# A change to a kernel

A Trainium2 kernel in raw Bass. Each change is traced through the code before it is run; then its result is given, and at the end why.

## The inputs

From the reference program:

~~~python
D_MODEL = 1024
BATCH = 1
SEQ = 512
DEPTH = 1
DEC_BATCH = 1
DEC_SEQ = 2048
PAST_LEN = 128
GRID_W = 64
GLA_HEADS = 4
GLA_DK = 64
GLA_DV = 128
GLA_LOWRANK = 16
GLA_TAU = 16.0
GLA_CHUNK = 64
NA_HEADS = 8
NA_DH = 64
NA_WIN_R = 8
NA_WIN_C = 16
NA_QBLOCK_C = 16
NA_BAND_C = 32
MIX_W = GLA_HEADS * GLA_DV + NA_HEADS * NA_DH
D_FF = 2816
CONV_W = 3
LN_EPS = 1e-5
RMS_EPS = 1e-6
DEEPNORM_ALPHA = (2.0 * DEPTH) ** 0.25
DEEPNORM_BETA = (8.0 * DEPTH) ** -0.25
IN_SIZES = (GLA_HEADS * GLA_DK, GLA_HEADS * GLA_DK, GLA_HEADS * GLA_DV, GLA_HEADS * GLA_DV,
            2 * GLA_LOWRANK, NA_HEADS * NA_DH, NA_HEADS * NA_DH, NA_HEADS * NA_DH)
IN_W = sum(IN_SIZES)
kernel_name = 'hymba_gla_natten_deepnorm_encoder'
_drawn_inputs = setup_inputs
def setup_inputs(seed: int = 0) -> dict:
    key = jax.random.key(seed)
    ks = jax.random.split(key, 24)
    nrm = lambda k, shape, scale: jax.random.normal(k, shape, jnp.float32) * scale
    gain = lambda k, shape: 1.0 + 0.02 * jax.random.normal(k, shape, jnp.float32)
    return {
        'x_prompt': nrm(ks[0], (BATCH, SEQ, D_MODEL), 1.0),
        'x_sample': nrm(ks[1], (DEC_BATCH, DEC_SEQ, D_MODEL), 1.0),
        'ln_in_g': gain(ks[2], (D_MODEL,)),
        'ln_in_b': nrm(ks[3], (D_MODEL,), 0.02),
        'w_in': nrm(ks[4], (DEPTH, D_MODEL, IN_W), D_MODEL ** -0.5),
        'gla_gate_w_fwd': nrm(ks[5], (DEPTH, GLA_LOWRANK, GLA_HEADS * GLA_DK), GLA_LOWRANK ** -0.5),
        'gla_gate_b_fwd': nrm(ks[6], (DEPTH, GLA_HEADS * GLA_DK), 0.1),
        'gla_gate_w_bwd': nrm(ks[7], (DEPTH, GLA_LOWRANK, GLA_HEADS * GLA_DK), GLA_LOWRANK ** -0.5),
        'gla_gate_b_bwd': nrm(ks[8], (DEPTH, GLA_HEADS * GLA_DK), 0.1),
        'gla_norm_g': gain(ks[9], (DEPTH, GLA_DV)),
        'na_rpb': nrm(ks[10], (DEPTH, NA_HEADS, 2 * NA_WIN_R - 1, 2 * NA_WIN_C - 1), 0.1),
        'w_out': nrm(ks[11], (DEPTH, MIX_W, D_MODEL), DEEPNORM_BETA * MIX_W ** -0.5),
        'ln1_g': gain(ks[12], (DEPTH, D_MODEL)),
        'ln1_b': nrm(ks[13], (DEPTH, D_MODEL), 0.02),
        'w_up': nrm(ks[14], (DEPTH, D_MODEL, 2 * D_FF), D_MODEL ** -0.5),
        'conv_w': nrm(ks[15], (DEPTH, CONV_W, 2 * D_FF), CONV_W ** -0.5),
        'conv_b': nrm(ks[16], (DEPTH, 2 * D_FF), 0.02),
        'w_down': nrm(ks[17], (DEPTH, D_FF, D_MODEL), DEEPNORM_BETA * D_FF ** -0.5),
        'ln2_g': gain(ks[18], (DEPTH, D_MODEL)),
        'ln2_b': nrm(ks[19], (DEPTH, D_MODEL), 0.02),
    }
def setup_inputs(seed=0):
    import zlib
    import numpy as np
    out = dict(_drawn_inputs(seed))
    spreads = {}
    factors = {'gla_gate_w_fwd': 3.559,
     'gla_gate_b_fwd': 8.0,
     'gla_gate_w_bwd': 3.74,
     'gla_gate_b_bwd': 8.0,
     'gla_norm_g': 8.0,
     'na_rpb': 8.0,
     'ln1_g': 2.77,
     'conv_b': 6.759,
     'ln2_g': 8.43,
     'ln2_b': 8.253,
     'ln1_b': 6.307}
    for name, (base, spread) in spreads.items():
        noise = np.random.default_rng([zlib.crc32(name.encode()), seed]).standard_normal(out[name].shape)
        drawn = base * np.exp(spread * noise) if base else spread * noise
        out[name] = __import__('jax').numpy.asarray(drawn.astype(out[name].dtype))
    for name, factor in factors.items():
        out[name] = (out[name] * factor).astype(out[name].dtype)
    return out
~~~

## The kernel

This version passes the check below. Parts that the changes do not touch are left out, as marked.

~~~python
from contextlib import ExitStack
import concourse.bass as bass
from concourse import mybir
import numpy as np
ALU = mybir.AluOpType
ACT = mybir.ActivationFunctionType
F32 = mybir.dt.float32
F32R = mybir.dt.float32r
I32 = mybir.dt.int32
AX_X = mybir.AxisListType.X
P = 128
D = 1024
KC = D // P
T_PROMPT, T_SAMPLE = 512, 2048
TOK = T_PROMPT + T_SAMPLE
BLK = 512
NBLK = TOK // BLK
TPB = BLK // P
NT = TOK // P
GLA_H, DK, DV, LOWRANK, TAU, CHUNK = 4, 64, 128, 16, 16.0, 64
# ... lines 21 to 29 left out
UNITS = 4
def by_blocks(eng, n, body):
    with eng.Fori(0, n - 1) as b:
# ... lines 33 to 36 left out
def hold(eng, sem, value):
    eng.wait_ge(sem, value)
    eng.nop(nofuse=True)
# ... lines 40 to 44 left out
class Store:
# ... lines 46 to 48 left out
    def sb(self, name, shape, dt=F32):
        return self.ctx.enter_context(self.nc.sbuf_tensor(f"{self.stage}_{name}", shape, dt))
    def ps(self, name, shape, dt=F32):
        return self.ctx.enter_context(self.nc.psum_tensor(f"{self.stage}_{name}", shape, dt))
    def sem(self, name):
        if self.cleared:
            return self.nc.alloc_semaphore(name=f"{self.stage}_{name}")
        self.sems.append(self.ctx.enter_context(self.nc.semaphore(f"{self.stage}_{name}")))
        return self.sems[-1]
    def pool_dma_sem(self, name):
        return self.ctx.enter_context(self.nc.semaphore(f"{self.stage}_{name}"))
    def start(self):
        with self.nc.Block() as block:
            @block.sync
            def _(sp):
                for sem in self.sems:
                    sp.sem_inc(sem, START)
NPASS = 4
PER_PASS = NBLK * KC
NSTEP = NPASS * PER_PASS
QK, VG01, VG23, NV = range(NPASS)
VG_BLOCKS = range(VG01 * NBLK, NV * NBLK)
VG_W = 2 * P
XRING, WRING, RAWS, TILES = 6, 10, 3, 8
TURN_AHEAD, LOAD_AHEAD = 3, 5
# ... lines 74 to 90 stand in the diff
        return [s + by for s in steps]
    def before(steps, n):
        return sum(s < n for s in steps)
    def upto(steps, n):
        return sum(s <= n for s in steps)
# ... lines 96 to 117 stand in the diff
        st = Store(nc, ctx, "front", cleared=True)
        ident = st.sb("ident", [P, P])
        xr = st.sb("xr", [P, XRING, 2, BLK], F32R)
        w = st.sb("w", [P, WRING, 2, BLK], F32R)
        raw = st.sb("raw", [P, RAWS, BLK])
        region = st.sb("region", [P, TILES, D])
        flat = region[:].rearrange("p t d -> p (t d)")
        gains = st.sb("gains", [P, 2, D])
        lr_raw, lrw = st.sb("lr_raw", [P, KC, 2 * LOWRANK]), st.sb("lrw", [P, KC, 4 * LOWRANK], F32R)
        out_lr = st.sb("out_lr", [4 * LOWRANK, BLK])
        out = st.sb("out", [P, UNITS, BLK])
        reset = st.sb("reset", [P, BLK])
        stats, agg = st.sb("stats", [P, TILES, 2, 6]), st.sb("agg", [P, TILES, 2])
        std, rstd = (st.sb(n, [P, TILES]) for n in ("std", "rstd"))
        eps, rms_eps = st.sb("eps", [P, 1]), st.sb("rms_eps", [P, 1])
        wg, bg = st.sb("wg", [4 * LOWRANK, GLA_H, P]), st.sb("bg", [P, GLA_H])
# ... lines 134 to 163 left out
        turned, x_hi, x_lo = st.sem("turned"), st.sem("x_hi"), st.sem("x_lo")
        xt_stored = [st.sem(f"xt_stored_{i}") for i in range(XRING)]
        xt_in = [st.sem(f"xt_in_{i}") for i in range(XRING)]
        w_in = [st.sem(f"w_in_{i}") for i in range(RAWS)]
        w_hi, w_lo = st.sem("w_hi"), st.sem("w_lo")
        lrw_hi, lrw_lo = st.sem("lrw_hi"), st.sem("lrw_lo")
        stepped, acc_done = st.sem("stepped"), st.sem("acc_done")
        copied = [st.sem(f"copied_{u}") for u in range(UNITS)]
        gated, gate_gained = st.sem("gated"), st.sem("gate_gained")
        out_stored = [st.sem(f"out_stored_{u}") for u in range(UNITS)]
        lr_done, lr_copied, lr_stored = st.sem("lr_done"), st.sem("lr_copied"), st.sem("lr_stored")
        lr_in, qk_in, v_in = ([st.sem(f"{n}_{i}") for i in range(2)] for n in ("lr_in", "qk_in", "v_in"))
        z_done, z_copied, soft_step = st.sem("z_done"), st.sem("z_copied"), st.sem("soft_step")
        la_done, cum_done, rest_done = st.sem("la_done"), st.sem("cum_done"), st.sem("rest_done")
        exp_done = st.sem("exp_done")
# ... lines 179 to 185 stand in the diff
        a_done, a_masked, o_done = st.sem("a_done"), st.sem("a_masked"), st.sem("o_done")
        squared, o_rooted, o_inverted, normed = (st.sem(n) for n in ("squared", "o_rooted", "o_inverted", "normed"))
        o_turned, o_hi, o_lo = st.sem("o_turned"), st.sem("o_hi"), st.sem("o_lo")
        mix_stored = [st.sem(f"mix_stored_{i}") for i in range(2)]
        block = ctx.enter_context(nc.Block())
        NIN, NOUT = len(ins), len(outs)
        LAST_OUT = max(out_step) + 10
        STEPS = max(NSTEP + TAIL, LAST_OUT + 1)
        def need(eng, sem, value):
            if value > 0:
# ... lines 196 to 203 stand in the diff
        def w_place_free(eng, m):
            if m >= WRING:
                p, kc = divmod(m - WRING, KC)
                eng.wait_ge(stepped, p * PER_PASS + PER_PASS - KC + kc + 1)
        def splits_at(n):
            return [m for m in range(NPASS * KC) if max(split_step(m), -1) == n]
        def is_kc(n, kc):
            return 0 <= n < NSTEP and n % KC == kc
        def ready_tile(eng, T):
            eng.wait_ge(gained, 2 * (T + 1))
        def lanes(direction):
            return slice(0, DK) if direction == 0 else slice(DK, P)
        def tok_rows(b, t):
            return slice(b * BLK + t * P, b * BLK + (t + 1) * P)
        def cols(b):
            return slice(b * BLK, (b + 1) * BLK)
        @block.sync
        def _(sp):
# ... lines 222 to 225 left out
                sp.dma_start(region[:, T % TILES, :], x[T * P:(T + 1) * P, :]).then_inc(x_in[T % TILES], 16)
            def store_xln(T):
                ready_tile(sp, T)
                sp.dma_start(xln[T * P:(T + 1) * P, :], region[:, T % TILES, :]).then_inc(xln_stored[T % TILES], 16)
            def load_w(m):
                if m >= RAWS:
                    sp.wait_ge(w_lo, m - RAWS + 1)
                sp.dma_start(raw[:, m % RAWS, :], w_pass[m // KC, m % KC]).then_inc(w_in[m % RAWS], 16)
            def store_xt(m):
                sp.wait_ge(x_lo, m + 1)
                sp.dma_start(xt_s[m // KC, m % KC], xr[:, m % XRING].bitcast(F32)).then_inc(xt_stored[m % XRING], 16)
            def load_xt(n):
                m = n % PER_PASS
                if n - XRING < PER_PASS:
                    sp.wait_ge(xt_stored[(n - XRING) % XRING], 16 * ((n - XRING) // XRING + 1))
# ... lines 241 to 249 stand in the diff
                        sp.wait_ge(copied[u], blk + 1)
                        sp.dma_start(tok_v[tok_rows(b, u), pair], out[:, u, 0:VG_W]).then_inc(out_stored[u], 16)
                    for u in range(UNITS):
                        sp.wait_ge(gate_gained, VG_BLOCKS.index(blk) * UNITS + u + 1)
                        sp.dma_start(tok_g[tok_rows(b, u), pair], out[:, u, VG_W:]).then_inc(out_stored[u], 16)
                    return
                for u in range(UNITS):
                    sp.wait_ge(copied[u], blk + 1)
                    dst = qk_s[u, :, cols(b)] if p == QK else tok_nv[tok_rows(b, u), :]
                    sp.dma_start(dst, out[:, u, :]).then_inc(out_stored[u], 16)
            def copy_bias(a, side):
                src = rpb_pad[side::2, ROWS_U - 1 - a:ROWS_U - 1 - a + BIAS_ROWS, :].rearrange("h (o r) x -> h o (r x)", o=1)
# ... lines 262 to 269 stand in the diff
            def load_lr(i):
                b = ins[i][1]
                if i >= 2:
                    sp.wait_ge(z_done, i - 1)
                sp.wait_ge(lr_stored, 16 * (b + 1))
                sp.dma_start(lr[:, i % 2, :], lr_s[:, cols(b)]).then_inc(lr_in[i % 2], 16)
            def load_qk(i):
                h, b = ins[i]
                if i >= 2:
                    sp.wait_ge(k_end_done, i - 1)
                    sp.wait_ge(k_in_done, i - 1)
                    sp.wait_ge(q_in_done, i - 1)
                sp.wait_ge(out_stored[h], 16 * (QK * NBLK + b + 1))
                for d in range(2):
                    sp.dma_start(k[lanes(d), i % 2, :], qk_s[h, DK:P, cols(b)]).then_inc(qk_in[i % 2], 16)
# ... lines 285 to 287 left out
            def load_v(i):
                h, b = ins[i]
# ... lines 290 to 293 left out
            def store_kq(i):
                h, b = ins[i]
# ... lines 296 to 298 left out
            def load_out(j):
                h, b = outs[j]
                i = in_no[h, b]
                if j >= 2:
                    sp.wait_ge(o_done, j - 1)
# ... lines 304 to 312 left out
            def store_mix(j):
                h, b = outs[j]
# ... lines 315 to 334 left out
            for n in range(STEPS):
# ... lines 336 to 348 left out
                    if b + 1 < NBLK and kc in (5, 6):
                        for t in (2 * (kc - 5), 2 * (kc - 5) + 1):
                            store_xln((b + 1) * TPB + t)
                    if b + 2 < NBLK and kc in (5, 6):
                        for t in (2 * (kc - 5), 2 * (kc - 5) + 1):
                            load_x((b + 2) * TPB + t)
                if n and n % KC == 0 and n <= NSTEP:
                    store_out(n // KC - 1)
                    if n <= PER_PASS:
                        store_lr(n // KC - 1)
                for i in at(shifted(in_step, -3), n):
                    load_lr(i)
                for i in at(in_step, n):
                    load_qk(i)
                for i in at(shifted(in_step, 4), n):
# ... lines 364 to 372 stand in the diff
            for u in range(UNITS):
                sp.wait_ge(out_stored[u], 16 * stored_by(NPASS * NBLK))
            sp.wait_ge(rep_done, 32 * ROWS_U)
            for i in range(TILES):
                sp.wait_ge(xln_stored[i], 16 * len(range(i, NT, TILES)))
            for i in range(2):
                sp.wait_ge(mix_stored[i], 32 * len(range(i, NOUT, 2)))
        @block.gpsimd
        def _(pool):
            def gain_gate(blk, u):
                tile = out[:, u, VG_W:].rearrange("p (h d) -> p h d", d=DV)
                wide = norm_gain[:].rearrange("p (h d) -> p h d", h=1).to_broadcast([P, 2, DV])
                pool.wait_ge(gated, VG_BLOCKS.index(blk) * UNITS + u + 1)
                pool.tensor_tensor(tile, tile, wide, ALU.mult).then_inc(gate_gained, 1)
            def scale_keys(i):
# ... lines 388 to 393 left out
            for n in range(STEPS):
                p, b, kc = n // PER_PASS, n % PER_PASS // KC, n % KC
                if p in (VG01, VG23) and kc == KC - 1:
# ... lines 397 to 401 left out
        def _(act):
# ... lines 403 to 413 left out
            def slice_hi(m):
                act.wait_ge(turned, m + 1)
                if m >= XRING:
                    act.wait_ge(stepped, m - XRING + 1)
                    act.wait_ge(xt_stored[m % XRING], 16 * (m // XRING))
                act.activation(xr[:, m % XRING, 0, :], bank[:, m % 2, :], ACT.Copy).then_inc(x_hi, 1)
            def evict(n, u):
                blk = n // KC
                if u < UNITS - 1:
                    act.wait_ge(acc_done, blk * (UNITS - 1) + u + 1)
                else:
                    act.wait_ge(stepped, n + 1)
                need(act, out_stored[u], 16 * stored_by(blk))
                if blk in VG_BLOCKS:
# ... lines 428 to 431 left out
                act.wait_ge(lr_done, b + 1)
                need(act, lr_stored, 16 * b)
                act.activation(out_lr[:], bank[0:4 * LOWRANK, 2, :], ACT.Copy).then_inc(lr_copied, 1)
            def softplus(i):
                h, s = ins[i][0], i % 2
                act.wait_ge(z_done, i + 1)
                need(act, k_turned, i - 1)
                act.activation(z[:, s, :], ps_z, ACT.Identity, bias=bg[:, h:h + 1]).then_inc(z_copied, 1)
                act.wait_ge(z_copied, i + 1)
                need(act, q_in_done, i - 1)
                act.activation(e[:, s, :], z[:, s, :], ACT.Abs).then_inc(soft_step, 1)
                act.wait_ge(soft_step, 3 * i + 1)
                act.activation(e[:, s, :], e[:, s, :], ACT.Exp, scale=-1.0).then_inc(soft_step, 1)
                act.wait_ge(soft_step, 3 * i + 2)
                act.activation(e[:, s, :], e[:, s, :], ACT.Ln, bias=1.0).then_inc(soft_step, 1)
# ... lines 447 to 455 stand in the diff
                               scale=1.0 / TAU).then_inc(exp_done, 1)
                act.activation(decay[DK:P, h % 2, chunks], e[DK:P, s, 0::CHUNK], ACT.Exp,
                               scale=1.0 / TAU).then_inc(exp_done, 1)
                need(act, kq_stored[s], 16 * (i // 2))
                act.activation(kq[:, s, 0, :], e[:, s, :], ACT.Exp, scale=-1.0 / TAU).then_inc(exp_done, 1)
                act.activation(kq[:, s, 1, :], e[:, s, :], ACT.Exp, scale=1.0 / TAU).then_inc(exp_done, 1)
            def copy_keys(i):
                act.wait_ge(k_turned, i + 1)
                if i >= 2:
                    act.wait_ge(u_done, 2 * (i - 1))
# ... lines 466 to 473 stand in the diff
                    act.wait_ge(u_done, 2 * i + half + 1)
                    first = b * CPB + half + 1
                    count = GT - 1 if half and first - 1 + CPB - 2 in [c1 - 1 for _, c1 in SEQS] else GT
                    act.activation(state[h % 2][0:DK, first:first + 2 * count - 1:2, :],
                                   ps_u[0:DK, half, 0:count * DV].rearrange("p (t d) -> p t d", d=DV),
                                   ACT.Copy).then_inc(u_fwd, 1)
            def squares(j):
                act.wait_ge(o_done, j + 1)
                need(act, o_inverted, j)
                for t in range(GT):
                    ins_ = act.activation(square[:, t, :], ps_o[:, t * DV:(t + 1) * DV], ACT.Square,
                                          accum_out=ss[:, t:t + 1])
                ins_.then_inc(squared, 1)
                act.wait_ge(squared, j + 1)
                need(act, normed, j)
# ... lines 489 to 497 left out
            for n in range(-1, STEPS):
# ... lines 499 to 520 left out
                for i in at(copy_at, n):
# ... lines 522 to 528 left out
                for j in at(hi_at, n):
                    out_hi(j)
                for j in at(root_at, n):
                    squares(j)
        @block.vector
        def _(dve):
# ... lines 535 to 560 left out
            def slice_lo(m):
                dve.wait_ge(x_hi, m + 1)
                dve.tensor_tensor(xr[:, m % XRING, 1, :], bank[:, m % 2, :], xr[:, m % XRING, 0, :].bitcast(F32),
                                  ALU.subtract).then_inc(x_lo, 1)
            def evict(n, u):
                blk = n // KC
                if blk in VG_BLOCKS:
                    dve.wait_ge(gated, VG_BLOCKS.index(blk) * UNITS + u + 1)
                else:
                    dve.wait_ge(acc_done, blk * (UNITS - 1) + u + 1)
                need(dve, out_stored[u], 16 * stored_by(blk))
                width = VG_W if blk in VG_BLOCKS else BLK
                dve.tensor_copy(out[:, u, 0:width], acc[:, u, 0:width]).then_inc(copied[u], 1)
            def cumulate(i):
# ... lines 575 to 580 left out
                dve.tensor_tensor_scan(e[DK:P, s, ::-1], reset[DK:P, :], z[DK:P, s, ::-1], 0.0,
                                       ALU.mult, ALU.add).then_inc(cum_done, 1)
                dve.wait_ge(cum_done, 2 * (i + 1))
                for d, end in ((0, CHUNK - 1), (1, 0)):
                    by_chunk = e[lanes(d), s, :].rearrange("p (c i) -> p c i", i=CHUNK)
                    whole = by_chunk[:, :, end:end + 1].to_broadcast([DK, CPB, CHUNK])
                    dve.tensor_tensor(z[lanes(d), s, :].rearrange("p (c i) -> p c i", i=CHUNK), whole, by_chunk,
                                      ALU.subtract).then_inc(rest_done, 1)
            def scale(i):
                s = i % 2
                dve.wait_ge(qk_in[s], 64 * (i // 2 + 1))
                dve.wait_ge(exp_done, 5 * i + 1)
                dve.tensor_tensor(z[:, s, :], k[:, s, :], z[:, s, :], ALU.mult).then_inc(k_end_done, 1)
                dve.wait_ge(exp_done, 5 * i + 5)
                dve.scalar_tensor_tensor(kq[:, s, 1, :], q[:, s, :], DK ** -0.5, kq[:, s, 1, :],
# ... lines 596 to 603 stand in the diff
                    dve.wait_ge(u_done, 2 * i + half + 1)
                    skip = int(half == 0 and b * CPB in [c0 for c0, _ in SEQS])
                    first = b * CPB + half - 1 + 2 * skip
                    count = GT - skip
                    dve.tensor_copy(state[h % 2][DK:P, first:first + 2 * count - 1:2, :],
# ... lines 609 to 619 stand in the diff
                                         ALU.mult, ALU.add).then_inc(done, 1)
            def mask(j):
                need(dve, o_done, j)
                dve.wait_ge(a_done, j + 1)
                for d, (ps, a) in enumerate(((ps_f, a_f), (ps_b, a_b))):
                    m = causal[:, d:d + 1, :].to_broadcast([P, GT, P])
                    ins_ = dve.copy_predicated(a[:], m, ps.rearrange("p (t i) -> p t i", i=P))
                ins_.then_inc(a_masked, 1)
            def normalise(j):
                dve.wait_ge(o_rooted, j + 1)
                dve.reciprocal(rinv[:], rinv[:]).then_inc(o_inverted, 1)
                dve.wait_ge(o_inverted, j + 1)
                dve.wait_ge(og_in[j % 2], 16 * (j // 2 + 1))
                need(dve, o_turned, j)
                for t in range(GT):
# ... lines 635 to 642 left out
            for c0, c1 in SEQS:
                dve.memset(state_a[0:DK, c0, :], 0.0).then_inc(consts_set, 1)
                dve.memset(state_a[DK:P, c1 - 1, :], 0.0).then_inc(consts_set, 1)
# ... lines 646 to 656 left out
            for n in range(-1, STEPS):
# ... lines 658 to 678 left out
                if n == PER_PASS:
# ... lines 680 to 682 left out
                    for c0, c1 in SEQS:
                        dve.memset(state[1][0:DK, c0, :], 0.0).then_inc(state_set, 1)
                        dve.memset(state[1][DK:P, c1 - 1, :], 0.0).then_inc(state_set, 1)
                for m in splits_at(n):
                    split(m)
                for i in at(copy_at, n):
# ... lines 689 to 691 left out
                for j in at(mask_at, n):
                    mask(j)
                for j in at(lo_at, n):
                    out_lo(j)
                for j in at(norm_at, n):
# ... lines 697 to 702 left out
        def _(pe):
            def turn(m):
                b, kc = divmod(m, KC)
# ... lines 706 to 714 left out
            def dense(n):
                p, b, kc = n // PER_PASS, n % PER_PASS // KC, n % KC
                blk, m = n // KC, p * KC + kc
                if p == 0:
                    pe.wait_ge(x_lo, n + 1)
                else:
                    uses = len(range(n % XRING, n + 1, XRING)) - len(range(n % XRING, PER_PASS, XRING))
                    pe.wait_ge(xt_in[n % XRING], 16 * uses)
                if b == 0:
                    pe.wait_ge(w_lo, m + 1)
                xh, xl = xr[:, n % XRING, 0, :], xr[:, n % XRING, 1, :]
# ... lines 726 to 736 left out
                for u in range(UNITS):
                    part = slice(u * P, (u + 1) * P)
                    if kc == 0:
                        need(pe, copied[u], blk)
# ... lines 741 to 748 left out
            def logits(i, n):
                h, s = ins[i][0], i % 2
# ... lines 751 to 764 left out
            def chunk_sums(i, n):
                pe.wait_ge(k_tok_done, i + 1)
                pe.wait_ge(v_in[i % 2], 16 * (i // 2 + 1))
                need(pe, u_fwd, 2 * i)
                need(pe, u_bwd, 2 * i)
# ... lines 770 to 775 left out
                                       start=True, stop=True)
                        if t == GT - 1:
                            mm.then_inc(u_done, 1)
            def scores(j, n):
                pe.wait_ge(okq_in[j % 2], 16 * (j // 2 + 1))
                need(pe, z_copied, upto(logit_at, n))
                need(pe, k_tok_done, upto(turn_at, n))
                need(pe, a_masked, j)
                for t in range(GT):
                    part = slice(t * P, (t + 1) * P)
                    for d, ps in enumerate((ps_f, ps_b)):
                        mm = pe.matmul(ps[:, part], okq[lanes(d), j % 2, 0, part], okq[lanes(d), j % 2, 1, part],
                                       start=True, stop=True)
                mm.then_inc(a_done, 1)
            def outputs(j, n):
# ... lines 791 to 798 stand in the diff
                for t in range(GT):
                    part = slice(t * P, (t + 1) * P)
                    pe.matmul(ps_o[:, part], a_f[:, t, :], ov[:, j % 2, t, :], start=True, stop=False)
                    pe.matmul(ps_o[:, part], a_b[:, t, :], ov[:, j % 2, t, :], start=False, stop=True)
                    for c in range(2):
                        rows = slice(c * CHUNK, (c + 1) * CHUNK)
                        col = t * P + c * CHUNK
                        mm = pe.matmul(ps_o[rows, part], okq[:, j % 2, 1, col:col + CHUNK],
                                       state[h % 2][:, b * CPB + 2 * t + c, :], start=False, stop=True,
                                       skip_group_check=True)
                mm.then_inc(o_done, 1)
            def turn_back(j, n):
                pe.wait_ge(normed, j + 1)
                need(pe, o_lo, j)
                need(pe, u_fwd, 2 * upto(sum_at, n))
                need(pe, u_bwd, 2 * upto(sum_at, n))
# ... lines 815 to 847 left out
UNITS_NA = ((0, 2, 4, 0), (2, 3, 4, 8), (3, 4, 0, 20), (5, 4, 0, 20), (7, 3, 0, 36))
# ... lines 849 to 852 left out
PARTS = ((8, 4, 12, 4), (20, 0, 16, 12), (36, 0, 12, 16), (0, 4, 8, 20))
# ... lines 854 to 857 left out
N_WRING, N_XRING, N_AHEAD, N_S = 12, 8, 6, 4
def natten_masks():
    a, c = np.divmod(np.arange(P), QB_C)
    col = np.full((P, 3, BAND), MASKED, np.float32)
    kc = np.arange(BAND)[None, :]
    for t, start in enumerate((np.maximum(c - 8, 0), c, np.minimum(c + 8, 16))):
        col[:, t][(kc >= start[:, None]) & (kc < start[:, None] + WIN_C)] = 0.0
    row = np.full((P, TABLE_ROWS), MASKED, np.float32)
    for at, e0, n, start in ((0, 4, 8, np.full(P, 4)), (8, 4, 12, np.maximum(a, 4)),
                             (20, 0, 16, a), (36, 0, 12, np.minimum(a, 4))):
# ... lines 868 to 870 left out
def natten(nc, xt_s, w_pair, tok_v, rpb_rep, col_mask, row_mask, ident_in, mix_hi, mix_lo):
# ... lines 872 to 876 left out
    def at(n, by):
        return [j for j, s in enumerate(start) if s + by == n]
    with nc.cleanup_on_exit(), ExitStack() as ctx:
        st = Store(nc, ctx, "near", cleared=True)
# ... lines 881 to 884 left out
        xr = st.sb("xr", [P, N_XRING, 2, BLK], F32R)
# ... lines 886 to 900 left out
        xt_in = [st.sem(f"xt_in_{i}") for i in range(N_XRING)]
# ... lines 902 to 913 left out
        def need(eng, sem, value):
            if value > 0:
                eng.wait_ge(sem, value)
        def half_of(side):
            return slice(side * DH, (side + 1) * DH)
        def split_step(m):
            p, kc = divmod(m, KC)
# ... lines 921 to 923 left out
        def w_place_free(eng, m):
            if m >= N_WRING:
                p, kc = divmod(m - N_WRING, KC)
                eng.wait_ge(stepped, p * PER_PASS + PER_PASS - KC + kc + 1)
# ... lines 928 to 934 left out
        def _(sp):
            def load_xt(n):
                _, b, kc = where(n)
                need(sp, stepped, n - N_XRING + 1)
                sp.dma_start(xr[:, n % N_XRING].bitcast(F32), xt_s[b, kc]).then_inc(xt_in[n % N_XRING], 16)
# ... lines 940 to 959 left out
            def store(j):
                p, u, _ = jobs[j]
# ... lines 962 to 964 left out
                for hl, dst in enumerate((mix_hi, mix_lo)):
# ... lines 966 to 977 left out
            for n in range(STEPS):
# ... lines 979 to 985 left out
                for i, (_, _, after) in enumerate(GROUPS_AFTER):
# ... lines 987 to 998 left out
        def _(pool):
            pool.wait_ge(consts_in, 48)
            for p in range(PAIRS):
                pool.wait_ge(bias_in, (p + 1) * 16 * ROWS_U)
                for i, (row, e0, n, after) in enumerate(PARTS):
                    if p:
                        pool.wait_ge(biased, 2 * ((p - 1) * JOBS + after))
                    done = (p * len(PARTS) + i) * 6
                    for side in range(2):
                        for t, x in enumerate(COL_AT):
                            pool.tensor_tensor(table[:, side, t, row:row + n, :], bias[:, side, e0:e0 + n, x:x + BAND],
                                               cmask[:, t:t + 1, :].to_broadcast([P, n, BAND]), ALU.add).then_inc(col_added, 1)
                    for side in range(2):
                        for t in range(3):
                            part = table[:, side, t, row:row + n, :]
                            pool.wait_ge(col_added, done + side * 3 + t + 1)
# ... lines 1015 to 1017 left out
        def _(act):
# ... lines 1019 to 1060 left out
        def _(dve):
# ... lines 1062 to 1077 left out
            def add_bias(j):
                p, u, cb = jobs[j]
                _, groups, _, row = UNITS_NA[u]
# ... lines 1081 to 1125 left out
        def _(pe):
            def dense(n):
                p, b, kc = where(n)
                B, m = n // KC, p * KC + kc
                pe.wait_ge(xt_in[n % N_XRING], 16 * (n // N_XRING + 1))
                if n % PER_PASS < KC:
                    pe.wait_ge(w_lo, m + 1)
                xs = xr[:, n % N_XRING, 0, :], xr[:, n % N_XRING, 1, :]
# ... lines 1134 to 1143 left out
            def scores(j):
                p, u, cb = jobs[j]
                first, groups, _, _ = UNITS_NA[u]
                pe.wait_ge(qk_lo, 2 * (p * NBLK + (4, 1, 2, 3, 3)[u] + 1))
                need(pe, biased, 2 * j)
                for i, (a, b) in enumerate(((0, 0), (0, 1), (1, 0))):
# ... lines 1150 to 1165 left out
            def weigh_values(j):
                p, u, cb = jobs[j]
                first, groups, _, _ = UNITS_NA[u]
                pe.wait_ge(pt_act, j + 1)
                pe.wait_ge(pt_dve, j + 1)
                if cb == 0:
                    need(pe, o_lo, unit_no(j))
                    for i, (g0, g1, _) in enumerate(GROUPS_AFTER):
# ... lines 1174 to 1191 left out
HALF = D // 2
EDGE = 2
# ... lines 1194 to 1211 left out
def trunk(nc, xln, mix_hi, mix_lo, w_out, w_up, w_down, wo_s, wu_s, wd_s, conv, ln1_g, ln1_b, ln2_g, ln2_b, ident_in,
          x1, y_all):
    table = slot_table()
    place = {key: n for n, key in enumerate(table)}
    fresh = [b == 0 for _, b, _ in table]
    fresh_no, load_no, store_no = [], [], []
    loads, stores = [0] * NW, [0] * NW
    for n in range(len(table)):
        fresh_no.append(sum(fresh[:n]))
        store_no.append(stores[n % NW])
# ... lines 1222 to 1225 left out
        load_no.append(loads[n % NW])
    n_fresh = sum(fresh)
    with ExitStack() as ctx:
        st = Store(nc, ctx, "trunk")
# ... lines 1230 to 1234 left out
        hb = st.sb("hb", [P, 2, 2, BLK + EDGE])
# ... lines 1236 to 1274 left out
        last_sum, last_in, last_out = st.sem("last_sum"), st.sem("last_in"), st.sem("last_out")
# ... lines 1276 to 1278 left out
        def need(eng, sem, value):
            if value > 0:
                eng.wait_ge(sem, value)
# ... lines 1282 to 1295 left out
        def ring_free(eng, n):
            if n >= NW:
                eng.wait_ge(w_used, n - NW + 1)
                if fresh[n - NW]:
                    eng.wait_ge(w_stored[n % NW], 16 * (store_no[n - NW] + 1))
        def load_split(eng, n):
            stage, b, j = table[n]
            ring_free(eng, n)
            if b == LAST and stage == DOWN and j >= NW:
                eng.wait_ge(acc_step, 4 * (j - NW + 1))
            if b == 1:
                first = place[stage, 0, j]
                eng.wait_ge(w_stored[first % NW], 16 * (store_no[first] + 1))
            src = (wo_s, wu_s, wd_s)[stage][j]
            eng.dma_start(w[:, n % NW].bitcast(F32), src).then_inc(w_in[n % NW], 16)
        def gk_free(eng, b, r):
            if r >= NGK:
                old = r - NGK
                if old % 2:
                    eng.wait_ge(w_used, place[DOWN, b, old // 2] + 1)
                else:
                    eng.wait_ge(gk_used, b * FC + old // 2 + 1)
            elif b < LAST:
                eng.wait_ge(w_used, place[MIX, b + 1, SLOTS_MIX // 2 + r // 2] + 1)
# ... lines 1320 to 1330 left out
        def _(sp):
            def scratch_of(key):
                stage, _, j = key
# ... lines 1334 to 1337 left out
            def load_m(b, kc):
# ... lines 1339 to 1341 left out
                for hl, src in enumerate((mix_hi, mix_lo)):
                    sp.dma_start(m[:, hl, kc].bitcast(F32), src[kc * P:(kc + 1) * P, cols]).then_inc(m_in[kc], 16)
            unstored = []
            for n, (stage, b, j) in enumerate(table):
                if fresh[n]:
# ... lines 1347 to 1351 left out
                    unstored.append(n)
# ... lines 1353 to 1370 left out
        def _(pool):
# ... lines 1372 to 1420 left out
            pool.dma_start(y_last, x1[TOK - 1:TOK, :]).then_inc(last_in, 16)
            finish(LAST, 0)
            for i, t in enumerate(range(1, TPB)):
# ... lines 1424 to 1432 left out
        def _(act):
# ... lines 1434 to 1450 left out
            def up(b, u):
                c, s = divmod(u, 2)
# ... lines 1453 to 1457 left out
                act.activation(hb[:, i, s, at:at + BLK], ps_h[:, u % NBANK, :], ACT.Copy)
# ... lines 1459 to 1472 left out
            for n, (stage, b, j) in enumerate(table):
# ... lines 1474 to 1509 left out
        def _(dve):
# ... lines 1511 to 1534 left out
            def statistics(b, stage):
                k = norms(b, stage)
                for t in range(TPB):
                    ins = measure(b, stage, 1, t)
                ins.then_inc(stats_done, 1)
                dve.wait_ge(stats_done, k + 1)
                for t in range(TPB):
                    ins = dve.bn_aggr(agg[:, t, :], stats[:, t].rearrange("p h s -> p (h s)"))
                ins.then_inc(var_done, 1)
# ... lines 1544 to 1572 left out
            def edge_in(b, c, s):
                if b:
# ... lines 1575 to 1577 left out
                    dve.tensor_copy(hb[:, c % 2, s, 0:EDGE], carry[:, c, s, :]).then_inc(edge_set, 1)
# ... lines 1579 to 1585 left out
            def up(b, u):
                c, s = divmod(u, 2)
# ... lines 1588 to 1594 left out
                dve.scalar_tensor_tensor(out, hb[:, i, s, a_j:a_j + BLK], tap[:, a_j:a_j + 1], out,
                                         ALU.mult, ALU.add).then_inc(conv_step, 1)
                if b:
                    need(dve, edge_set, ((b - 1) * FC + c) * 2 + s + 1)
                    dve.tensor_copy(carry[:, c, s, :], hb[:, i, s, BLK:BLK + EDGE]).then_inc(edge_saved, 1)
# ... lines 1600 to 1604 left out
                dve.scalar_tensor_tensor(out, hb[:, i, s, b_j:b_j + BLK], tap[:, b_j:b_j + 1], out,
# ... lines 1606 to 1610 left out
            def last_token():
                dve.wait_ge(edge_saved, (NBLK - 1) * 2 * FC)
                for j in range(2):
                    for s in range(2):
                        ins = dve.tensor_tensor(last_t[:, j, s, :], carry[:, :, s, j], cw[:, :, 1 - s, j], ALU.mult)
                    ins.then_inc(last_step, 1)
# ... lines 1617 to 1619 left out
                for s in range(2):
                    ins = dve.tensor_tensor(last_t[:, 0, s, :], last_t[:, 0, s, :], cw[:, :, 1 - s, 3], ALU.add)
                ins.then_inc(last_step, 1)
# ... lines 1623 to 1627 left out
            def last_rows(j):
                n = place[DOWN, LAST, j]
                half, pair = divmod(j, SLOTS_DOWN // 2)
# ... lines 1631 to 1642 left out
            dve.memset(hb[:, :, :, 0:1], 0.0).then_inc(consts_set, 1)
            dve.memset(hb[:, :, :, BLK + 1:BLK + 2], 0.0).then_inc(consts_set, 1)
# ... lines 1645 to 1647 left out
            for n, (stage, b, j) in enumerate(table):
# ... lines 1649 to 1696 left out
            end = 2 * NBLK - 1
            def end_norm(i, agg_of, std_of, rstd_of, offset_of, stats_of):
                dve.wait_ge(stats_done, end + i + 1)
                dve.bn_aggr(agg_of, stats_of).then_inc(var_done, 1)
                dve.wait_ge(std_done, end + i + 1)
                dve.reciprocal(rstd_of, std_of).then_inc(rstd_done, 1)
                dve.wait_ge(rstd_done, end + i + 1)
# ... lines 1704 to 1709 left out
            dve.wait_ge(last_in, 16)
# ... lines 1711 to 1715 left out
            for half in range(2):
                ins = dve.bn_stats(stats_last[:, half, :], y_last[:, half * HALF:(half + 1) * HALF])
            ins.then_inc(stats_done, 1)
# ... lines 1719 to 1725 left out
            for i, t in enumerate(range(1, TPB)):
# ... lines 1727 to 1729 left out
        def _(pe):
            def ready(n):
# ... lines 1732 to 1763 left out
            def mix(n, b, j):
                half, pair = divmod(j, SLOTS_MIX // 2)
# ... lines 1766 to 1778 left out
            def down(n, b, j):
                half, pair = divmod(j, SLOTS_DOWN // 2)
# ... lines 1781 to 1795 left out
            for n, (stage, b, j) in enumerate(table):
                ready(n)
# ... lines 1798 to 1815 left out
def encoder(nc, a, y_all):
# ... lines 1817 to 1819 left out
    xt_s, qk_s = scratch("xt_s", NBLK, KC, P, 2, BLK), scratch("qk_s", GLA_H, P, TOK)
    lr_s, kq_s = scratch("lr_s", 4 * LOWRANK, TOK), scratch("kq_s", GLA_H, NBLK, P, 2, BLK)
# ... lines 1822 to 1825 left out
    project_gla(nc, a["x"], a["ln_in_g"], a["ln_in_b"], a["w_pass"], a["w_lr"], a["w_gate"], a["b_gate"],
                a["gla_norm_g"], a["ident"], a["causal"], a["rpb_pad"], xln, xt_s, qk_s, lr_s, kq_s,
                tok_v, tok_g, tok_nv, rpb_rep, mix_hi, mix_lo)
    natten(nc, xt_s, a["w_pair"], tok_nv, rpb_rep, a["col_mask"], a["row_mask"], a["ident"], mix_hi, mix_lo)
    trunk(nc, xln, mix_hi, mix_lo, a["w_out"], a["w_up"], a["w_down"], wo_s, wu_s, wd_s, a["conv"],
          a["ln1_g"], a["ln1_b"], a["ln2_g"], a["ln2_b"], a["ident"], x1, y_all)
def layouts(x_prompt, x_sample, ln_in_g, ln_in_b, w_in, gla_gate_w_fwd, gla_gate_b_fwd, gla_gate_w_bwd,
# ... lines 1833 to 1836 left out
    cut = np.cumsum([GLA_H * DK, GLA_H * DK, GLA_H * DV, GLA_H * DV, 2 * LOWRANK, NA_H * DH, NA_H * DH])
    gq, gk, gv, gg, glr, nq, nk, nv = np.split(w, cut, axis=1)
    by_head = np.stack([gq.reshape(D, GLA_H, DK), gk.reshape(D, GLA_H, DK)], axis=2).reshape(D, UNITS * P)
    half = GLA_H * DV // 2
    passes = np.stack([by_head] + [np.concatenate([gv[:, i:i + half], gg[:, i:i + half]], axis=1) for i in (0, half)] + [nv])
    pairs = np.stack([nq.reshape(D, PAIRS, P), nk.reshape(D, PAIRS, P)], axis=2).transpose(1, 0, 2, 3)
    w_gate = np.zeros((GLA_H, 2 * LOWRANK, P), np.float32)
    w_gate[:, :LOWRANK, :DK] = np.asarray(gla_gate_w_fwd)[0].reshape(LOWRANK, GLA_H, DK).transpose(1, 0, 2)
    w_gate[:, LOWRANK:, DK:] = np.asarray(gla_gate_w_bwd)[0].reshape(LOWRANK, GLA_H, DK).transpose(1, 0, 2)
    w_gate = np.concatenate([w_gate, w_gate], axis=1).transpose(1, 0, 2)
    b_gate = np.concatenate([np.asarray(v)[0].reshape(GLA_H, DK) for v in (gla_gate_b_fwd, gla_gate_b_bwd)], axis=1)
# ... lines 1848 to 1882 left out
~~~

## The check

Each version is built for the chip and then run in the instruction-level simulator with its race detector on. The run must end, and the outputs must be finite and agree with the reference within bounds. A version can fail by a data race, a semaphore race, a deadlock, NaN or inf, wrong values, a read of memory that it has not written, or a refusal by the build. The simulator fills memory that was never written with NaN and refuses most reads of bytes that still belong to an earlier tile.

## Change 1, to the kernel above

~~~diff
--- before.py
+++ after.py
@@ -74,17 +74,24 @@
 GT = TPB
 SEQS = ((0, T_PROMPT // CHUNK), (T_PROMPT // CHUNK, NCHUNK))
 CPB = BLK // CHUNK
-IN_AT = {0: [45, 53, 61, 69, 77], 1: [49, 57, 65, 73, 81], 2: [109, 113, 117, 121, 125], 3: [129, 133, 137, 141, 145]}
-OUT_AT = {0: [96, 99, 102, 105, 108], 1: [112, 116, 120, 124, 128], 2: [144, 148, 152, 155, 158],
-          3: [160, 163, 166, 169, 172]}
+UP_BLOCKS, DOWN_BLOCKS = tuple(range(NBLK)), tuple(range(NBLK - 1, -1, -1))
+IN_BLOCKS = (UP_BLOCKS, UP_BLOCKS, DOWN_BLOCKS, DOWN_BLOCKS)
+OUT_BLOCKS = (DOWN_BLOCKS, DOWN_BLOCKS, UP_BLOCKS, UP_BLOCKS)
+PASS_BLOCKS = (UP_BLOCKS, UP_BLOCKS, DOWN_BLOCKS, UP_BLOCKS)
+IN_AT = {0: [46, 61, 65, 69, 77], 1: [53, 57, 73, 81, 85], 2: [91, 96, 112, 115, 118], 3: [109, 125, 128, 131, 134]}
+OUT_AT = {0: [88, 92, 95, 99, 104], 1: [107, 110, 113, 119, 122], 2: [129, 132, 135, 138, 142],
+          3: [145, 148, 151, 154, 157]}
 TAIL = 4
 def project_gla(nc, x, ln_g, ln_b, w_pass, w_lr, w_gate, b_gate, norm_g, ident_in, causal_in,
                 rpb_pad, xln, xt_s, qk_s, lr_s, kq_s, tok_v, tok_g, tok_nv, rpb_rep, mix_hi, mix_lo):
-    ins = sorted(((h, b) for h in range(GLA_H) for b in range(NBLK)), key=lambda hb: IN_AT[hb[0]][hb[1]])
-    outs = [(h, b) for h in range(GLA_H) for b in range(NBLK)]
+    ins = sorted(((h, b) for h in range(GLA_H) for b in range(NBLK)),
+                 key=lambda hb: IN_AT[hb[0]][IN_BLOCKS[hb[0]].index(hb[1])])
+    outs = [(h, b) for h in range(GLA_H) for b in OUT_BLOCKS[h]]
     in_no = {hb: i for i, hb in enumerate(ins)}
-    in_step = [IN_AT[h][b] for h, b in ins]
-    out_step = [OUT_AT[h][b] for h, b in outs]
+    out_no = {hb: j for j, hb in enumerate(outs)}
+    in_step = [IN_AT[h][IN_BLOCKS[h].index(b)] for h, b in ins]
+    out_step = [OUT_AT[h][OUT_BLOCKS[h].index(b)] for h, b in outs]
+    out_load = [max(s - 4, out_step[j - 2] + 5) if j >= 2 else s - 4 for j, s in enumerate(out_step)]
     def at(steps, n):
         return [i for i, s in enumerate(steps) if s == n]
     def shifted(steps, by):
@@ -96,22 +103,28 @@
     logit_at, turn_at, sum_at = in_step, shifted(in_step, 6), shifted(in_step, 8)
     soft_at, cum_at, exp_at, scale_at, ktok_at, copy_at = (shifted(in_step, k) for k in (1, 2, 3, 4, 7, 9))
     score_at, o_at, back_at = out_step, shifted(out_step, 2), shifted(out_step, 6)
-    mask_at, root_at, norm_at, hi_at, lo_at = (shifted(out_step, k) for k in (1, 3, 4, 7, 8))
+    mask_at, root_at, norm_at, hi_at, lo_at = (shifted(out_step, k) for k in (1, 3, 4, 6, 7))
     fwd = [(c, c + 1) for c0, c1 in SEQS for c in range(c0, c1 - 1)]
-    bwd = [(c, c - 1) for c0, c1 in SEQS for c in range(c1 - 1, c0, -1)]
-    CHAIN = len(fwd)
+    bwd = [(c, c - 1) for c0, c1 in reversed(SEQS) for c in range(c1 - 1, c0, -1)]
+    def early(h):
+        return int(IN_BLOCKS[h] == DOWN_BLOCKS)
     def chain_steps():
         todo = {}
         for h in range(GLA_H):
-            n = 0
-            for b in range(NBLK):
+            d, n = early(h), 0
+            for b in IN_BLOCKS[h]:
                 ready = copy_at[in_no[h, b]] + 1
-                for i in range(sum(CPB * b <= c < CPB * (b + 1) for c, _ in fwd)):
-                    todo.setdefault(ready + i // 2, []).append((h, 0, n))
+                for i in range(sum(CPB * b <= c < CPB * (b + 1) for c, _ in (fwd, bwd)[d])):
+                    todo.setdefault(ready + i // 2, []).append((h, d, n))
                     n += 1
-            start, end = copy_at[in_no[h, NBLK - 1]] + 1, OUT_AT[h][0]
-            for i in range(CHAIN):
-                todo.setdefault(start + i * (end - start) // CHAIN, []).append((h, 1, i))
+            d, n, begin = 1 - d, 0, copy_at[in_no[h, IN_BLOCKS[h][-1]]] + 1
+            for b in OUT_BLOCKS[h]:
+                count = sum(CPB * b <= to < CPB * (b + 1) for _, to in (fwd, bwd)[d])
+                end = out_step[out_no[h, b]] + 1
+                for i in range(count):
+                    todo.setdefault(begin + i * (end - begin) // count, []).append((h, d, n))
+                    n += 1
+                begin = end
         return todo
     updates = chain_steps()
     with nc.cleanup_on_exit(), ExitStack() as ctx:
@@ -179,7 +192,7 @@
         k_end_done, k_in_done, q_in_done = st.sem("k_end_done"), st.sem("k_in_done"), st.sem("q_in_done")
         k_turned, k_tok_done, u_done = st.sem("k_turned"), st.sem("k_tok_done"), st.sem("u_done")
         u_fwd, u_bwd = st.sem("u_fwd"), st.sem("u_bwd")
-        fwd_step, bwd_step = ([st.sem(f"{n}_{i}") for i in range(2)] for n in ("fwd_step", "bwd_step"))
+        fwd_step, bwd_step = ([st.sem(f"{n}_{h}") for h in range(GLA_H)] for n in ("fwd_step", "bwd_step"))
         rep_done = st.sem("rep_done")
         kq_stored = [st.sem(f"kq_stored_{i}") for i in range(2)]
         okq_in, ov_in, og_in = ([st.sem(f"{n}_{i}") for i in range(2)] for n in ("okq_in", "ov_in", "og_in"))
@@ -196,8 +209,16 @@
                 eng.wait_ge(sem, value)
         def stored_by(blk):
             return blk + sum(i < blk for i in VG_BLOCKS)
-        def chains(h):
-            return (h // 2 + 1) * CHAIN
+        def made(d, b):
+            return 1 + max(n for n, (_, to) in enumerate((fwd, bwd)[d]) if to // CPB == b)
+        def used(d, b):
+            return 1 + max(n for n, (c, _) in enumerate((fwd, bwd)[d]) if c // CPB == b)
+        def outputs_past(eng, h, b):
+            if h >= 2:
+                eng.wait_ge(o_done, out_no[h - 2, max(b - 1, 0)] + 1)
+        def block_of(n):
+            p, k = divmod(n // KC, NBLK)
+            return PASS_BLOCKS[p][k]
         def split_step(m):
             p, kc = divmod(m, KC)
             return (p - 1) * PER_PASS + PER_PASS - KC - 1 + kc if p else kc - TURN_AHEAD
@@ -241,9 +262,9 @@
                 if n < 2 * PER_PASS:
                     sp.wait_ge(xt_stored[m % XRING], 16 * (m // XRING + 1))
                 sp.wait_ge(stepped, n - XRING + 1)
-                sp.dma_start(xr[:, n % XRING].bitcast(F32), xt_s[m // KC, m % KC]).then_inc(xt_in[n % XRING], 16)
+                sp.dma_start(xr[:, n % XRING].bitcast(F32), xt_s[block_of(n), n % KC]).then_inc(xt_in[n % XRING], 16)
             def store_out(blk):
-                p, b = divmod(blk, NBLK)
+                p, b = blk // NBLK, block_of(blk * KC)
                 if blk in VG_BLOCKS:
                     pair = slice((p - VG01) * VG_W, (p - VG01 + 1) * VG_W)
                     for u in range(UNITS):
@@ -262,8 +283,9 @@
                 dst = rpb_rep[:, a, :, side * BIAS_ROWS * RPB_C:(side + 1) * BIAS_ROWS * RPB_C]
                 sp.dma_start(dst, src.to_broadcast([PAIRS, QB_C, BIAS_ROWS * RPB_C])).then_inc(rep_done, 16)
             def vg_stored(h, b):
+                p = VG01 + h // 2
                 for u in range(UNITS):
-                    sp.wait_ge(out_stored[u], 16 * stored_by((VG01 + h // 2) * NBLK + b + 1))
+                    sp.wait_ge(out_stored[u], 16 * stored_by(p * NBLK + PASS_BLOCKS[p].index(b) + 1))
             def store_lr(b):
                 sp.wait_ge(lr_copied, b + 1)
                 sp.dma_start(lr_s[:, cols(b)], out_lr[:]).then_inc(lr_stored, 16)
@@ -364,9 +386,9 @@
                     load_v(i)
                 for i in at(shifted(in_step, 6), n):
                     store_kq(i)
-                for j in at(shifted(out_step, -4), n):
+                for j in at(out_load, n):
                     load_out(j)
-                for j in at(shifted(out_step, 9), n):
+                for j in at(shifted(out_step, 8), n):
                     store_mix(j)
                 if NV * PER_PASS <= n < NSTEP and n % 2 == 0 and n % PER_PASS < 4 * ROWS_U:
                     copy_bias(*divmod(n % PER_PASS // 2, 2))
@@ -447,9 +469,9 @@
             def decays(i):
                 (h, b), s = ins[i], i % 2
                 act.wait_ge(rest_done, 2 * (i + 1))
-                if b == 0 and h >= 2:
-                    act.wait_ge(bwd_step[h % 2], chains(h - 2))
-                    act.wait_ge(fwd_step[h % 2], chains(h - 2))
+                if h >= 2:
+                    act.wait_ge(bwd_step[h - 2], used(1, b))
+                    act.wait_ge(fwd_step[h - 2], used(0, b))
                 chunks = slice(b * CPB, (b + 1) * CPB)
                 act.activation(z[:, s, :], z[:, s, :], ACT.Exp, scale=1.0 / TAU).then_inc(exp_done, 1)
                 act.activation(decay[0:DK, h % 2, chunks], e[0:DK, s, CHUNK - 1::CHUNK], ACT.Exp,
@@ -466,8 +488,7 @@
                 act.activation(k_tok[:, i % 2], ps_k.rearrange("p (t d) -> p t d", d=P), ACT.Copy).then_inc(k_tok_done, 1)
             def copy_sums(i):
                 h, b = ins[i]
-                if b == 0 and h >= 2:
-                    act.wait_ge(o_done, (h - 1) * NBLK)
+                outputs_past(act, h, b)
                 if (h, b) == (1, 0):
                     act.wait_ge(state_set, 2 * len(SEQS))
                 for half in range(2):
@@ -596,8 +617,7 @@
                                          ALU.mult, ALU.mult).then_inc(q_in_done, 1)
             def copy_sums(i):
                 h, b = ins[i]
-                if b == 0 and h >= 2:
-                    dve.wait_ge(o_done, (h - 1) * NBLK)
+                outputs_past(dve, h, b)
                 if (h, b) == (1, 0):
                     dve.wait_ge(state_set, 2 * len(SEQS))
                 for half in range(2):
@@ -609,11 +629,11 @@
                                     ps_u[DK:P, half, skip * DV:].rearrange("p (t d) -> p t d", d=DV)).then_inc(u_bwd, 1)
             def update(h, d, n):
                 c, to = (fwd, bwd)[d][n]
-                done, sums = ((fwd_step[h % 2], u_fwd), (bwd_step[h % 2], u_bwd))[d]
-                need(dve, done, chains(h) - CHAIN + n)
-                last_in = in_no[h, c // CPB if d == 0 else NBLK - 1]
+                done, sums = ((fwd_step[h], u_fwd), (bwd_step[h], u_bwd))[d]
+                need(dve, done, n)
+                last_in = in_no[h, c // CPB if d == early(h) else IN_BLOCKS[h][-1]]
                 dve.wait_ge(sums, 2 * (last_in + 1))
-                if d == 0:
+                if d == early(h):
                     dve.wait_ge(exp_done, 5 * last_in + 3)
                 s = state[h % 2][lanes(d)]
                 dve.scalar_tensor_tensor(s[:, to, :], s[:, c, :], decay[lanes(d), h % 2, c:c + 1], s[:, to, :],
@@ -791,8 +811,8 @@
                 h, b = outs[j]
                 pe.wait_ge(a_masked, j + 1)
                 pe.wait_ge(ov_in[j % 2], 16 * (j // 2 + 1))
-                pe.wait_ge(fwd_step[h % 2], chains(h))
-                pe.wait_ge(bwd_step[h % 2], chains(h))
+                pe.wait_ge(fwd_step[h], made(0, b))
+                pe.wait_ge(bwd_step[h], made(1, b))
                 need(pe, u_fwd, 2 * upto(sum_at, n))
                 need(pe, u_bwd, 2 * upto(sum_at, n))
                 need(pe, normed, j)
~~~

### Trace

**Step 1. The hunks in order.**
- Tables: new `IN_BLOCKS`, `OUT_BLOCKS`, `PASS_BLOCKS`, `IN_AT`, `OUT_AT`. `ins`, `outs`, `in_step`, `out_step` follow them; `out_no` and `out_load` are new.
- `hi_at`/`lo_at` go from +7/+8 to +6/+7. `bwd` visits the long sequence first. `chain_steps` gives each head an early and a late direction.
- `fwd_step`, `bwd_step`: one semaphore per head, four more in all.
- `chains` is replaced by `made`, `used`, `outputs_past`, `block_of`.
- `load_xt`, `store_out` map a position in a pass to a block; `vg_stored` maps a block to its position in the pass.
- `load_out` runs at `out_load`, `store_mix` at +8.
- `decays` waits per block before writing `decay`. Both `copy_sums` use `outputs_past` before writing `state`.
- `update` uses `early(h)`. `outputs` waits for `made(0, b)` and `made(1, b)`.

**Step 2. Orders by number.** NBLK=5, PER_PASS=40, CPB=8, 40 chunks. `ins` becomes (0,0)46, (1,0)53, (1,1)57, (0,1)61, (0,2)65, (0,3)69, (1,2)73, (0,4)77, (1,3)81, (1,4)85, (2,4)91, (2,3)96, (3,4)109, (2,2)112, (2,1)115, (2,0)118, (3,3)125, (3,2)128, (3,1)131, (3,0)134. `outs`: head 0 blocks 4..0 at 88, 92, 95, 99, 104; head 1 blocks 4..0 at 107, 110, 113, 119, 122; head 2 blocks 0..4 at 129, 132, 135, 138, 142; head 3 at 145..157. All twenty keys occur once. STEPS = max(164, 168), enough for the last `store_mix` at 165.

**Step 3. Does the reversed pass read or label the wrong block?** `block_of(80)` has p=2, k=0, giving 4; `block_of(119)` gives 0. `load_xt` reads `xt_s[block_of(n), n % KC]` and `store_out` takes `b` from `block_of(blk * KC)`, so rows match the input used. The `xt_stored` wait exists only for n < 80, where the order is upward and equals `m`; SP has by then waited for every tile, and pass 2 comes later on the same queue. `stored_by(p * NBLK + index + 1)` for (2,4) is after blk 10, stored at step 88. `load_v(10)` at 95 follows it. Some of the others: (2,3) stored 96, loaded 100; (2,2) 104/116; (2,1) 112/119; (2,0) 120/122; (0,0) 48/50; (0,3) 72/73; (0,4) 80/81. SP never waits for a store it has yet to issue.

**Step 4. Chain counts.** `fwd` is 7+31 = 38 pairs, `bwd` 39→38 … 9→8, then 7→6 … 1→0. Early head 0 by source: 7, 8, 8, 8, 7 = 38. Early head 2 (bwd, blocks 4..0): 8, 8, 8, 7, 7 = 38. Late head 0 by target, blocks 4..0: 7, 8, 8, 8, 7 = 38. Late head 2 fwd: 7, 7, 8, 8, 8 = 38. `n` is therefore complete and ascending, and `need(dve, done, n)` is met by earlier DVE updates.

`made(1,4)`=7, then 15, 23, 31, 38 for blocks 3..0; `made(0,b)` = 7, 14, 22, 30, 38. Each covers all targets in its block.

**Step 5. Does a late update read unset decay?** The late direction has no `exp_done` wait. Its `sums` wait is for the head's last input. Before this point DVE ran `scale` for that input with `dve.wait_ge(exp_done, 5 * i + 5)`, which covers all three decay-side increments of every earlier input. The read is ordered.

**Step 6. `state` reuse by heads 2 and 3.** For block b, ACT writes forward lanes 8b+1 … 8b+8; DVE writes backward lanes 8b−1 … 8b+6. The lowest old block touched is b−1. Head 0 outputs go downward, so `out_no[h - 2, max(b - 1, 0)] + 1` implies that outputs of b−1, b and b+1 are done. For (2,4): o_done ≥ 2, output at step 94, copy at 100. For (2,3): o_done ≥ 3, copy at 105. (3,4): output 112, copy 118.

Could head 0's late chain still need an overwritten chunk? Output (0,b−1) waited for `made(1, b-1)`, so the read of 8b−1 for target 8b−2 is finished; remaining updates read from 8(b−1) down. Forward: output (0,b+1) waited for `made(0, b+1)`, covering the read of 8b+8. Head 2's update 32→31 writes block 3's last chunk, after the same `copy_sums` wait. Its sum came with block 4, and block 3's copy writes 23..30 only, so it is not clobbered. The zero edges 0, 8 (forward) and 7, 39 (backward) stay untouched, through `skip` and `GT - 1`.

**Step 7. `decay` reuse.** (2,4) at step 94 waits for `used(1,4)`=8 and `used(0,4)`=38. Update n=7 of late head 0 is at 89, n=37 forward at 87+3=90. (2,3) at 99 needs 16: n=15 is at 93. (3,4) at 112 needs 8: head 1's n=7 is at 108. A source-based count matches `decay[..., c:c + 1]`. No wait points forward.

**Step 8. Same-step waits at the outputs.** (0,4): `outputs` at 90 needs forward n=37, traced by DVE in step 90. DVE's work for that output follows at 92, and nothing printed for DVE at 90 waits on that output. (2,0): output 131, backward n=37 at 128+3=131. (3,0): 147 and 147. Each closes similarly.

**Step 9. Does moving `out_hi` form a cycle?** ACT now runs it in the step of `turn_back`. That PE step waits for `u_fwd` up to `sum_at <= n`, and ACT copies those sums at sum+1. An equal step would lock. sum_at from 89: 89, 93, 99, 104, 117, 120, 123, 126, 133, 136, 139, 142. back_at: 94, 98, 101, 105, 110, 113, 116, 119, 125, 128, 135, 138, 141, 144, 148 and on. They are disjoint. sum_at = back−1 occurs (104/105), and ACT traces `copy_at` before `hi_at`. o_at (90, 94, 97, 101, 106, 109, 112, 115, 121, 124, 131, 134, 137, 140, 144…) is disjoint too, and so is o_at+1, which would matter if `chunk_sums` waits for `normed`; lines 770 to 775 are left out.

`scores` against logits and key turns: 88, 92, 95, 99, 104, 107, 110, 113, 119, 122, 129, 132, 135, 138, 142 meet neither 91, 96, 109, 112, 115, 118, 125, 128, 131, 134 nor those plus 6.

**Step 10. Three-step input spacing.** i−2 is at least 6 back. `load_qk` needs scale at +4; `softplus` needs the turn at +6 against its own +1, that is 6 ≤ 7; `copy_keys` needs sums at +8 against 6+7. logits(15) and turn(13) now share step 118; their bank waits lie in left-out lines. `scores` guards `ps_z` and `ps_k` separately, each 512 columns, so one whole bank apiece.

**Step 11. Output loads.** `out_load` for 95 is 93, for 110 is 109, for 157 is 156: always before scoring and after the normalising of j−2 at +4. `kq` stores precede: (0,4) 83/84, (2,0) 124/125, (3,0) 140/143. `mix` slot: store at out[j−2]+8, next `out_hi` at least 6+6. Four extra semaphores fit.

**Step 12. Weighing.** No race, cycle or wrong index was found. The riskiest new access is head 2's write of `state[0]` while head 0's backward chain still runs, closed by `eng.wait_ge(o_done, out_no[h - 2, max(b - 1, 0)] + 1)` with `made`. The remaining risk is a same-step cycle in the left-out waits. The forecast is a pass.

Verdict before the run: it passes the check (chance of passing: 83 in 100).

### Result

The version passed the check. It also gave the right result on a Trainium2 chip.

## Why change 1 passed

A near version deadlocked:

~~~text
DeadlockException: Deadlock detected!
simulate(): machine quiescent with 9 timeline(s) still parked — deadlock:
  Core 0: PE waits for DVE, DVE waits for PE.
  Core 0: PE is stuck at I-7180 (EventSemaphore, just before kernel.py:798): front_normed (Sem202) is 2 and must be >= 3. DVE I-4022 (TensorScalarPtr, kernel.py:658) would add 1, but comes 10 instructions after I-4007, where DVE is stuck; 17 more instructions would add to it.
  Core 0: DVE is stuck at I-4007 (TensorCopy, kernel.py:631): front_u_done (Sem180) is 20 and must be >= 21. PE I-7187 (Matmult, kernel.py:798) would add 1, but comes 7 instructions after I-7180, where PE is stuck; 19 more instructions would add to it.
[cut]
~~~

From that version to this one (the hunks that bear on the fault; 4 others are left out):

~~~diff
--- before.py
+++ after.py
@@ -79,6 +79,6 @@
 OUT_BLOCKS = (DOWN_BLOCKS, DOWN_BLOCKS, UP_BLOCKS, UP_BLOCKS)
 PASS_BLOCKS = (UP_BLOCKS, UP_BLOCKS, DOWN_BLOCKS, UP_BLOCKS)
-IN_AT = {0: [46, 54, 62, 70, 78], 1: [50, 58, 66, 74, 82], 2: [90, 98, 106, 114, 118], 3: [110, 122, 126, 130, 134]}
-OUT_AT = {0: [89, 92, 95, 98, 101], 1: [107, 111, 115, 119, 123], 2: [129, 132, 135, 138, 141],
+IN_AT = {0: [46, 61, 65, 69, 77], 1: [53, 57, 73, 81, 85], 2: [91, 96, 112, 115, 118], 3: [109, 125, 128, 131, 134]}
+OUT_AT = {0: [88, 92, 95, 99, 104], 1: [107, 110, 113, 119, 122], 2: [129, 132, 135, 138, 142],
           3: [145, 148, 151, 154, 157]}
 TAIL = 4
@@ -194,5 +193,5 @@
         k_turned, k_tok_done, u_done = st.sem("k_turned"), st.sem("k_tok_done"), st.sem("u_done")
         u_fwd, u_bwd = st.sem("u_fwd"), st.sem("u_bwd")
-        fwd_step, bwd_step = ([st.sem(f"{n}_{i}") for i in range(2)] for n in ("fwd_step", "bwd_step"))
+        fwd_step, bwd_step = ([st.sem(f"{n}_{h}") for h in range(GLA_H)] for n in ("fwd_step", "bwd_step"))
         rep_done = st.sem("rep_done")
         kq_stored = [st.sem(f"kq_stored_{i}") for i in range(2)]
@@ -211,10 +210,8 @@
         def stored_by(blk):
             return blk + sum(i < blk for i in VG_BLOCKS)
-        def chains(h):
-            return (h // 2 + 1) * CHAIN
-        def made(h, d, b):
-            return chains(h) - CHAIN + 1 + max(n for n, (_, to) in enumerate((fwd, bwd)[d]) if to // CPB == b)
-        def used(h, d, b):
-            return chains(h) - CHAIN + 1 + max(n for n, (c, _) in enumerate((fwd, bwd)[d]) if c // CPB == b)
+        def made(d, b):
+            return 1 + max(n for n, (_, to) in enumerate((fwd, bwd)[d]) if to // CPB == b)
+        def used(d, b):
+            return 1 + max(n for n, (c, _) in enumerate((fwd, bwd)[d]) if c // CPB == b)
         def outputs_past(eng, h, b):
             if h >= 2:
@@ -633,6 +630,6 @@
             def update(h, d, n):
                 c, to = (fwd, bwd)[d][n]
-                done, sums = ((fwd_step[h % 2], u_fwd), (bwd_step[h % 2], u_bwd))[d]
-                need(dve, done, chains(h) - CHAIN + n)
+                done, sums = ((fwd_step[h], u_fwd), (bwd_step[h], u_bwd))[d]
+                need(dve, done, n)
                 last_in = in_no[h, c // CPB if d == early(h) else IN_BLOCKS[h][-1]]
                 dve.wait_ge(sums, 2 * (last_in + 1))
~~~

The easiest break is `chunk_sums` falling too soon after an output. `chunk_sums` runs at input step +8 and DVE's `copy_sums` at +9. An output runs at out_step +2, and its `normalise` at +4, after `copy_sums` within a step.

In the near version, input 10 is (2,4) at 90, so its sums fall at 98. Output 2, scored at 95, ran at 97. PE stopped at `front_normed` >= 3 just before the matmul that would raise `front_u_done` to 21. DVE was already parked in `copy_sums(10)` at step 99, ahead of `normalise(2)` in the same step. The message names both sides of the cycle; the PE wait itself is in left-out lines.

The rule is that no sum step may equal out_step +3, nor, to be safe, +2. The message shows the +3 case (98 is 95+3); the +2 case is a guess, since the PE wait is in left-out lines. The new `IN_AT`/`OUT_AT` keep it: sums at 99 lie between 98 (95+3) and 101 (99+2), and the other sum steps also miss.

A second risk is the overlap of heads 0 and 2. Head 2's first backward update is at 101 and head 0's last at 104. With shared `bwd_step[h % 2]`, `need(dve, done, chains(h) - CHAIN + n)` would ask for 38 before DVE issues that last update, a DVE self-lock (not run). `bwd_step[h]` with `need(dve, done, n)` removes it.

The trace in hindsight. Step 9 decided it. It tested sum steps against o_at and o_at+1, "which would matter if `chunk_sums` waits for `normed`". That is the near version's cycle, though the wait rested on left-out lines; the message now confirms it. Recounting the sum steps 99, 104, 117, 120, 123, 126, 133, 136, 139, 142 gives no match.

Step 4 covers `need(dve, done, n)`, but does not say that shared semaphores would lock there.

Step 10 rested on unseen bank lines for `logits(15)` and `turn(13)` at step 118, and inferred from their 512 columns that `ps_z` and `ps_k` are whole banks, as their definitions are left out. The simulator pass settles that no race or cycle arose there; the chip run separately gave right results.

To carry over. When a hand-made step table for several in-order engines is changed, take each pair of stages that wait on each other and check every gap against the order in which each engine issues its work within a step, here sums against outputs +2 and +3. Where chains of two heads begin to overlap, check also whether a shared counting semaphore makes one wait for the other's later increments.
